# A change to a kernel

A Trainium2 kernel in Tile. Each change is traced through the code before it is run; then its result is given, and at the end why.

## The inputs

From the reference program:

~~~python
D_MODEL = 1024
BATCH = 1
SEQ = 1024
DEPTH = 1
N_META = 16
BLOCK = 128
HEAD_DIM = 64
ROPE_THETA = 10000.0
EPS = 1e-6
NEG_INF = -1e30
SA_HEADS = 8
SA_KV_HEADS = 1
TOPK_MAX = 256
IDX_HEADS = 4
IDX_DIM = 64
SW_HEADS = 8
SW_KV_HEADS = 2
WINDOW = 128
D_FF = 2816
IN_SIZES = (
    SA_HEADS * HEAD_DIM,
    SA_KV_HEADS * HEAD_DIM,
    SA_KV_HEADS * HEAD_DIM,
    IDX_HEADS * IDX_DIM,
    IDX_DIM,
    IDX_HEADS,
    SW_HEADS * HEAD_DIM,
    SW_KV_HEADS * HEAD_DIM,
    SW_KV_HEADS * HEAD_DIM,
    D_MODEL,
    D_MODEL,
)
IN_WIDTH = int(sum(IN_SIZES))
IN_SPLITS = tuple(int(v) for v in np.cumsum(IN_SIZES)[:-1])
kernel_name = "hybrid_dsa_swa_sink_macaron_meta"
_drawn_inputs = setup_inputs
def setup_inputs(seed: int = 0) -> dict:
    key = jax.random.key(seed)
    ks = jax.random.split(key, 20)
    f32 = jnp.float32
    nrm = lambda k, shape, fan_in: jax.random.normal(k, shape, f32) * (fan_in ** -0.5)
    gain = lambda k, shape: 1.0 + 0.01 * jax.random.normal(k, shape, f32)
    L = DEPTH
    return {
        "x": jax.random.normal(ks[0], (BATCH, SEQ, D_MODEL), f32),
        "meta_tokens": jax.random.normal(ks[1], (N_META, D_MODEL), f32),
        "norm_ffn1": gain(ks[2], (L, D_MODEL)),
        "w_ffn1_gate": nrm(ks[3], (L, D_MODEL, D_FF), D_MODEL),
        "w_ffn1_up": nrm(ks[4], (L, D_MODEL, D_FF), D_MODEL),
        "w_ffn1_down": nrm(ks[5], (L, D_FF, D_MODEL), D_FF),
        "norm_mix": gain(ks[6], (L, D_MODEL)),
        "w_in": nrm(ks[7], (L, D_MODEL, IN_WIDTH), D_MODEL),
        "sinks": 0.5 * jax.random.normal(ks[8], (L, SW_HEADS), f32),
        "w_branch_sparse": nrm(ks[9], (L, SA_HEADS * HEAD_DIM, D_MODEL), SA_HEADS * HEAD_DIM),
        "w_branch_swa": nrm(ks[10], (L, SW_HEADS * HEAD_DIM, D_MODEL), SW_HEADS * HEAD_DIM),
        "w_out": nrm(ks[11], (L, D_MODEL, D_MODEL), D_MODEL),
        "norm_ffn2": gain(ks[12], (L, D_MODEL)),
        "w_ffn2_gate": nrm(ks[13], (L, D_MODEL, D_FF), D_MODEL),
        "w_ffn2_up": nrm(ks[14], (L, D_MODEL, D_FF), D_MODEL),
        "w_ffn2_down": nrm(ks[15], (L, D_FF, D_MODEL), D_FF),
        "norm_final": gain(ks[16], (D_MODEL,)),
    }
def setup_inputs(seed=0):
    import zlib
    import numpy as np
    out = dict(_drawn_inputs(seed))
    spreads = {}
    factors = {'norm_ffn1': 8.0, 'norm_mix': 8.0, 'sinks': 8.0, 'norm_ffn2': 8.0, 'norm_final': 5.712}
    for name, (base, spread) in spreads.items():
        noise = np.random.default_rng([zlib.crc32(name.encode()), seed]).standard_normal(out[name].shape)
        drawn = base * np.exp(spread * noise) if base else spread * noise
        out[name] = __import__('jax').numpy.asarray(drawn.astype(out[name].dtype))
    for name, factor in factors.items():
        out[name] = (out[name] * factor).astype(out[name].dtype)
    return out
~~~

## The kernel

This version passes the check below. Parts that the changes do not touch are left out, as marked.

~~~python
import heapq
import re
from contextlib import ExitStack
import numpy as np
import concourse.bass as bass
import concourse.tile as tile
from concourse import mybir
from concourse._compat import with_exitstack
F16 = mybir.dt.float16
F32 = mybir.dt.float32
I32 = mybir.dt.int32
U16 = mybir.dt.uint16
AF = mybir.ActivationFunctionType
ALU = mybir.AluOpType
P = 128
D = 1024
KD = D // P
SEQ = 1024
META = 16
T = META + SEQ
DFF = 2816
NF = DFF // P
# ... lines 23 to 28 left out
EPS = 1e-6
BYTES = {F16: 2, F32: 4, I32: 4, U16: 2}
WS = 256.0
HS = 0.25
HW = (528, 512)
HS0 = (0, 528, 1040)
SUB_ALL = (((0, 272), (272, 528)), ((0, 512),))
SUB_TOK = (((0, 512),), ((0, 512),))
F_GROUPS = ((0, 6), (6, 12), (12, 18), (18, 22))
class View:
    def __init__(self, base, ops, shape, dt):
        self.base, self.ops, self.shape, self.dt = base, ops, tuple(shape), dt
    def _with(self, op, shape, dt=None):
        return View(self.base, self.ops + (op,), shape, dt or self.dt)
    def __getitem__(self, idx):
        ops = self.ops or (("box", idx),)
        shape = np.broadcast_to(np.int8(0), self.shape)[idx].shape
        return View(self.base, ops + (lambda x: x[idx],), shape, self.dt)
    def rearrange(self, pattern, **sizes):
        def groups(text):
            return [(a or b).split() for a, b in re.findall(r"\(([^)]*)\)|(\S+)", text)]
        left, right = (groups(side) for side in pattern.split("->"))
        size = dict(sizes)
        for names, n in zip(left, self.shape):
# ... lines 53 to 56 left out
        shape = [int(np.prod([size[a] for a in names])) for names in right]
        return self._with(lambda x: x.rearrange(pattern, **sizes), shape)
    def bitcast(self, dt):
        n = self.shape[-1] * BYTES[self.dt] // BYTES[dt]
        return self._with(lambda x: x.bitcast(dt), self.shape[:-1] + (n,), dt)
# ... lines 62 to 68 stand in the diff
        res = []
        for i, n in zip(idx, self.base.shape):
            if isinstance(i, int):
                res.append((i % n, i % n + 1))
            elif isinstance(i, slice) and (i.step in (None, 1)):
                a, b, _ = i.indices(n)
                res.append((a, b))
            else:
                res.append((0, n))
        return res
    def get(self):
        x = self.base.real()
        for op in self.ops:
            if not isinstance(op, tuple):
                x = op(x)
        return x
class Lazy(View):
    def __init__(self, shape, dt, make, key, bufs, whole):
        View.__init__(self, self, (), shape, dt)
        self.make, self.key, self.bufs, self.whole = make, key, bufs, whole
        self.made = None
        self.live = False
        self.seen = []
        self.last = self.first = None
    def real(self):
        if self.made is None:
            self.made = self.make()
        return self.made
TABLES = {AF.Sqrt: 0, AF.Silu: 1, AF.Exp: 2, AF.Tanh: 2, AF.Sign: 2}
def overlap(a, b):
    return a is None or b is None or all(x0 < y1 and y0 < x1 for (x0, x1), (y0, y1) in zip(a, b))
class Engine:
    def __init__(self, plan, name, real):
        self.__dict__.update(plan=plan, name=name, real=real)
    def __getattr__(self, op):
        return lambda *a, **k: self.plan.add(self, op, a, k)
class Plan:
    def __init__(self, nc, tc):
        self.nc, self.tc, self.on = nc, tc, False
        for name, real in (("tensor", "PE"), ("vector", "DVE"), ("scalar", "ACT"), ("gpsimd", "POOL"), ("sync", "SP")):
            setattr(self, name, Engine(self, real, getattr(nc, name)))
        self.items, self.old = [], []
        self.shift = 0
    def tile(self, pool, shape, dt, tag, name, bufs, psum=False):
# ... lines 113 to 118 left out
        shape = (outs or ins)[0].shape
# ... lines 120 to 147 left out
    def add(self, engine, op, args, kw):
        if not self.on:
            give = lambda x: x.get() if isinstance(x, View) else x
            return getattr(engine.real, op)(*[give(a) for a in args], **{k: give(v) for k, v in kw.items()})
        outs = [a for a in args[:1]] + [kw[k] for k in ("out", "accum_out") if k in kw]
        ins = list(args[1:]) + [v for k, v in kw.items() if k not in ("out", "accum_out")]
        outs = [o for o in outs if isinstance(o, View)]
        ins = [o for o in ins if isinstance(o, View)]
        i = len(self.items)
        busy, done = self.cost(engine.name, op, outs, ins)
        if engine.name == "ACT" and "accum_out" in kw:
            busy, done = busy + 0.1, done + 0.19
        deps, new = set(), []
        for views, write in ((ins, False), (outs, True)):
# ... lines 162 to 170 stand in the diff
                    b.first = i
                    if b.made is None:
                        new.append(b)
# ... lines 174 to 180 stand in the diff
    def run(self, keep=(), margin=0.25, early=0.0):
        items, names = self.items, ("PE", "DVE", "ACT", "POOL", "SP")
        count = len(items)
        kept = {id(t.base) for t in keep}
        waits = [0] * count
        users = [[] for _ in range(count)]
        ready = [0.0] * count
        dies = [[] for _ in range(count)]
        queues, free = {}, {}
        tiles = {}
        for i, it in enumerate(items):
            for j in it[6]:
                users[j].append(i)
            waits[i] = len(it[6]) + len(it[7])
            for b in it[7]:
                queues.setdefault(b.key, []).append((i, b))
                free.setdefault(b.key, [-early] * b.bufs)
                tiles[id(b)] = b
        for b in {id(b): b for b in self.old + [t.base for t in keep if t.base.made is not None]}.values():
            if b.key in free and free[b.key]:
                free[b.key].pop()
            tiles[id(b)] = b
        for b in tiles.values():
            if id(b) not in kept and b.last is not None:
                dies[b.last].append(b)
        for q in queues.values():
            q.reverse()
        future = {e: [] for e in names}
        now = {e: [] for e in names}
        clock = dict.fromkeys(names, 0.0)
        clock["SP"] = -early
        wire = [-early]
        pool_till, table = 0.0, None
        order, when = [], [0.0] * count
        def settle(i):
            e = items[i][0].name
            heapq.heappush(future[e], (ready[i], items[i][8], i))
        def grant(key):
            q, f = queues.get(key, ()), free[key]
# ... lines 220 to 230 left out
        for key in list(queues):
            grant(key)
        while len(order) < count:
            best = None
            for e in names:
                while future[e] and future[e][0][0] <= clock[e]:
                    _, p, i = heapq.heappop(future[e])
# ... lines 238 to 240 left out
                elif future[e]:
                    t = future[e][0][0]
                else:
                    continue
                if best is None or t < best[0]:
                    best = t, e
            t, e = best
# ... lines 248 to 254 stand in the diff
                    busy, done = busy + 1.3, done + 1.3
            clock[e] = t + busy
            end = t + done
            if e == "POOL" and op != "tensor_copy":
                pool_till = end
            if e == "SP":
                size = done - 2.2
                wire[0] = max(wire[0], t + 1.5) + size
                end = wire[0] + 1.2
            when[i] = t
            order.append(i)
            for j in users[i]:
                f = items[j][0].name
                lag = 0.04 if f == e else 0.07 + (margin if f == "PE" else 0.0)
                at = t if f == e == "PE" else end + lag
                ready[j] = max(ready[j], at)
                waits[j] -= 1
                if not waits[j]:
                    settle(j)
            for b in dies[i]:
                if b.key in free:
                    free[b.key].append(end + 0.1)
                    grant(b.key)
        self.on = False
        self.log = [(when[i], items[i]) for i in order]
        give = lambda x: x.get() if isinstance(x, View) else x
        with self.tc.manual_schedule(engines=ORDERED):
            for i in order:
                engine, op, args, kw = items[i][:4]
                getattr(engine.real, op)(*[give(a) for a in args], **{k: give(v) for k, v in kw.items()})
        for b in tiles.values():
            b.seen, b.first, b.last = [], None, None
        self.items, self.old = [], []
        return max(clock.values())
def blocks_of(subs):
    out = []
    for c0, c1 in subs:
        if (c1 - c0) % P:
            out.append((c0, c0 + META))
            c0 += META
        while c0 < c1:
            out.append((c0, c0 + P))
            c0 += P
    return out
@with_exitstack
def layer_kernel(ctx: ExitStack, tc: tile.TileContext, xT, gains, wgu1, wd1, win, wvi, wbs, wbw, wout,
                 wgu2, wd2, sinks, rope, m_swa0, m_swa, m_sp0, eye, out):
    nc = Plan(tc.nc, tc)
    cst = ctx.enter_context(tc.tile_pool(name="cst", bufs=1))
    big = ctx.enter_context(tc.tile_pool(name="big", bufs=1))
    dram = ctx.enter_context(tc.tile_pool(name="dram", bufs=1, space=bass.MemoryType.DRAM))
    ph = {}
    def new(pool, shape, dt, tag=None, name=None, bufs=1):
        return nc.tile(pool, shape, dt, tag or name, name, bufs, pool is ph.get("ps"))
    def open_phase(name):
        ph["stack"] = ExitStack()
        ph["sb"] = ph["stack"].enter_context(tc.tile_pool(name="sb" + name, bufs=1))
        ph["ps"] = ph["stack"].enter_context(
            tc.tile_pool(name="ps" + name, bufs=1, space=bass.MemoryType.PSUM))
# ... lines 314 to 316 left out
    def hp(shape, dt, name):
        return new(big, shape, dt, tag="hp", name=name, bufs=36)
    def ntmp(name):
        return new(big, [P, 528], F32, tag="nt", name=name, bufs=2)
    def tmp(shape, dt, name):
        return new(big, shape, dt, tag="late", name=name, bufs=8)
    atmp = tmp
    def mcst(shape, dt, name, bufs=1):
        return new(ph["sb"], shape, dt, tag=name, name=name, bufs=bufs)
    def mmps(name):
        return new(ph["ps"], [P, 512], F32, tag="mm", name=name, bufs=3)
    def qkps(name):
        return new(ph["ps"], [P, 512], F32, tag="qk", name=name, bufs=2)
    def trps(name):
        if not ph["mix"]:
            return new(ph["ps"], [P, ph["S"], 512], F32, tag="w", name=name, bufs=8 // ph["S"])[:, 0, :]
        return new(ph["ps"], [P, 512], F32, tag="tr", name=name, bufs=2)
    def small(w, name):
        pool = cst if name.startswith("n_") else ph["sb"]
        return new(pool, [P, w], F32, tag=name, name=name, bufs=2)
    def ptile(name):
# ... lines 338 to 352 stand in the diff
        st = new(big, [P, 1024], F32, tag="wst", name="wst", bufs=2)
        nc.sync.dma_start(st[:, :n], src)
        return st
    def split_w(sp, st, n):
        nc.scalar.activation(sp[:, 0, :n], st[:, :n], AF.Copy, scale=WS)
        nc.vector.scalar_tensor_tensor(sp[:, 1, :n], st[:, :n], WS, sp[:, 0, :n],
                                       op0=ALU.mult, op1=ALU.subtract)
    def wsp_tile():
        return new(big, [P, 2, 1024], F16, tag="wsp", name="wsp", bufs=4)
    def load_w(src, n, st=None):
        if st is None:
            st = load_raw(src, n)
        sp = wsp_tile()
        nc.shift = -300
        split_w(sp, st, n)
        nc.shift = 0
        return sp
    def mm3(ps, w, wcols, xt, xcols, start, stop):
        nc.tensor.matmul(ps, w[:, 0, wcols], xt[:, 0, xcols], start=start, stop=False)
        nc.tensor.matmul(ps, w[:, 0, wcols], xt[:, 1, xcols], start=False, stop=False)
        nc.tensor.matmul(ps, w[:, 1, wcols], xt[:, 0, xcols], start=False, stop=stop)
# ... lines 374 to 377 left out
    def square_into(k, hk, acc):
        w = hk.shape[1]
        if k == 0:
            nc.scalar.activation(acc[:, :w], hk, AF.Square)
        else:
            sq = ntmp("sq")
            nc.scalar.activation(sq[:, :w], hk, AF.Square)
            nc.vector.tensor_add(acc[:, :w], acc[:, :w], sq[:, :w])
    def new_acc():
        return new(big, [P, 528], F32, tag="acc", name="acc", bufs=2)
    def norm_stats(acc, subs):
        bl = blocks_of(subs)
        nb = len(bl)
        ps = trps("nsum")
        for j, (b0, _) in enumerate(bl):
            nc.tensor.matmul(ps[:, j:j + 1], acc[:, b0:b0 + P], ones, start=True, stop=True)
        a = small(8, "n_a")
        nc.vector.tensor_scalar(a[:, :nb], ps[:, :nb], 1.0 / D, EPS, op0=ALU.mult, op1=ALU.add)
        r = small(8, "n_r")
# ... lines 397 to 407 stand in the diff
        for s0, s1 in subs:
            ps = trps("nbc")
            for j, (b0, b1) in enumerate(bl):
                if s0 <= b0 < s1:
                    nc.tensor.matmul(ps[:, b0 - s0:b1 - s0], r[:, j:j + 1].to_broadcast([P, P]),
                                     ident[:, :b1 - b0], start=True, stop=True)
            res.append((s0, s1, ps))
        return res
    def fpage(shape, dt, name):
        return new(ph["sb"], shape, dt, tag="fp", name=name, bufs=19)
    def ftmp(name):
        return new(ph["sb"], [P, 528], F32, tag="ft", name=name, bufs=6)
    def fbtmp(name):
        return new(ph["sb"], [P, 528], F32, tag="fb", name=name, bufs=5)
    def wide(name):
        return new(ph["ps"], [P, ph["S"], 512], F32, tag="w", name=name, bufs=8 // ph["S"])
    def norm_u(r, hs, gi, subs, keep=False, saved=None):
        width = hs[0].shape[1]
        u = [hp([P, 2, width], F16, "u") for _ in range(KD)]
        rb = hp([P, width], F32, "rb") if keep else None
        for s0, s1, ps in norm_bcast(r, subs):
            w = s1 - s0
            for k in (range(KD) if saved is None else (0, 4, 1, 5, 2, 6, 3, 7)):
                if saved is not None and k % 4 < 2:
                    t = saved[k] = ftmp("un")
                else:
                    t = ntmp("un")
                nc.vector.scalar_tensor_tensor(t[:, :w], hs[k][:, s0:s1], g_all[:, gi, k:k + 1], ps[:, :w],
                                               op0=ALU.mult, op1=ALU.mult)
                nc.scalar.activation(u[k][:, 0, s0:s1], t[:, :w], AF.Copy)
                nc.vector.tensor_sub(u[k][:, 1, s0:s1], t[:, :w], u[k][:, 0, s0:s1])
            if keep:
                nc.scalar.activation(rb[:, s0:s1], ps[:, :w], AF.Copy)
        return (u, rb) if keep else u
    def ffn(u, rb, hs, gi, wgu, wd, other_half, passes, saved, before_passes):
        S = ph["S"]
        wa = hs[0][0].shape[1] // S
        wb = 512 // S
        va = lambda t: t[:, :S * wa].rearrange("p (s w) -> p s w", s=S)
        vb = lambda t: t[:, :512].rearrange("p (s w) -> p s w", s=S)
        def split_x(dst, src):
            nc.scalar.activation(dst[:, 0, :], src, AF.Copy)
            nc.vector.tensor_sub(dst[:, 1, :], src, dst[:, 0, :])
# ... lines 451 to 460 left out
        made = [0]
# ... lines 462 to 467 left out
                proj(ps[:, s, :c1 - c0], w, tiles, c0, c1)
        def pview(ps, x):
            return ps[:, :, :wa] if x == 0 else ps[:, 0:1, :512]
        def tview(t, x):
# ... lines 472 to 478 stand in the diff
                    weights[0] = wide_weights(*jobs[0][1:3])
                    fetch(1)
                    t_blocks.extend(make_t())
                for i in range(2):
                    pg = wide("pg")
                    plain(pg, ws[2 * i], u[x], x)
                    s = fbtmp("silu")
                    nc.scalar.activation(tview(s, x), pview(pg, x), AF.Silu, scale=1.0 / WS)
                    if (x, i) == (0, 1):
                        other_half()
                    pu = wide("pu")
                    plain(pu, ws[2 * i + 1], u[x], x)
                    nc.vector.scalar_tensor_tensor(tview(s, x), pview(pu, x), HS / WS, tview(s, x),
                                                   op0=ALU.mult, op1=ALU.mult)
                    vals[2 * i + x] = s
            return vals
        def combine(a1, b1, a2, b2, t1):
            nc.gpsimd.tensor_sub(vb(t1), vb(b1), va(a1)[:, :, :wb])
            nc.gpsimd.tensor_sub(vb(b1), vb(b2), vb(b1))
            nc.gpsimd.tensor_sub(va(a1)[:, :, :wb], vb(b2), vb(t1))
            nc.gpsimd.tensor_sub(va(a2), va(a2), va(a1))
            return t1, a1, b1, a2
        WT = (512, S * wa, 512, S * wa)
# ... lines 502 to 517 left out
                for lst, t, n in zip(res, combine(*tiles, ftmp("t1")), WT):
# ... lines 519 to 531 left out
        def sums(s1, s2, s3, s4, a11, a12, a21, a22):
            nc.vector.tensor_add(s1, a21, a22)
            nc.vector.tensor_sub(s2, s1, a11)
            nc.vector.tensor_sub(s3, a11, a21)
            nc.vector.tensor_sub(s4, a12, s2)
        def parts_of(x1, x2, x3, x4, n):
            return (x1, 0), (x1, n), (x2, 0), (x2, n), (x3, 0), (x3, n), (x4, 0)
        def high(sp, st, n):
            nc.scalar.activation(sp[:, 0, :n], st[:, :n], AF.Copy, scale=WS)
        def low(sp, st, n):
            nc.vector.scalar_tensor_tensor(sp[:, 1, :n], st[:, :n], WS, sp[:, 0, :n],
                                           op0=ALU.mult, op1=ALU.subtract)
        def sum_tiles():
            return [new(ph["sb"], [P, 1024], F32, tag="wS", name=n_, bufs=2) for n_ in ("sa", "sb")]
        def late_tiles():
            return (new(ph["sb"], [P, 2, 1024], F16, tag="ws", name="x3", bufs=2),
                    new(ph["sb"], [P, 2, 512], F16, tag="w4", name="x4", bufs=2))
# ... lines 549 to 562 left out
        weights, fetched = {}, {}
        def fetch(i):
            if i < len(jobs):
                n = 2 * jobs[i][3]
                fetched[i] = [load_raw(src, n) for src in jobs[i][1:3]]
        def prepare(i):
# ... lines 569 to 572 left out
            r1, r2 = fetched.pop(i)
            x1, x2 = wsp_tile(), wsp_tile()
            sa, sb = sum_tiles()
            x3, x4 = late_tiles()
# ... lines 577 to 595 left out
        def pump(t):
            while todo and t > 0:
                cost, step = todo.pop(0)
                step()
                t -= cost
        def drain():
            pump(1e9)
        def fast(weights, blocks, order):
            a11, a12, s2, s3, s1, s4, a22 = weights
            b11, b21, b22, t1, t2, t3, t4 = blocks
# ... lines 606 to 612 stand in the diff
                bank, w, tiles, stride, n, start = what[name]
                if bank not in banks:
                    banks[bank] = wide(bank)
                ps = banks[bank]
                product(ps, *w, tiles, stride, n, start, True)
                pump(share)
                yield name, ps[:, :, :n]
            drain()
        UP = ("p1", "p6", "p7", "p5", "c11", "p74", "p53")
        DOWN = ("p1", "p7", "p5", "p6", "c11", "p74", "p53")
        turn = [0]
        def joint(blocks, order):
            i = turn[0]
            turn[0] += 1
            own = prepare(i + 1)
            todo.extend(own[:7] + tail[:4] + own[7:10] + tail[4:] + own[10:])
            tail.clear()
            return fast(weights.pop(i), blocks, order)
        def half_products(m, blocks, first, done):
            make = fbtmp if m else ftmp
            for what, ps in joint(blocks, UP):
                if what == "p1":
                    base = fbtmp("base")
# ... lines 636 to 640 left out
                elif what == "p7":
                    c22 = make("c22")
                    nc.vector.tensor_add(vb(c22), ps, va(base)[:, :, :wb])
                elif what == "p5":
                    nc.vector.tensor_add(vb(c22), ps, vb(c22))
                    done(3, c22, vb(c22))
                elif what == "p74":
                    c21 = make("c21")
                    nc.vector.tensor_add(va(c21), ps, va(base))
                    done(2, c21, va(c21))
                else:
# ... lines 652 to 657 stand in the diff
                t = ftmp("g11")
                nc.scalar.activation(va(t), ps, AF.Silu, scale=1.0 / WS)
                gates[0] = (t, va(t))
            def done(i, t, v):
                if i == 1:
                    c = ftmp("g12")
                    nc.scalar.activation(vb(c), v, AF.Silu, scale=1.0 / WS)
                    gates[1] = (c, vb(c))
                else:
                    nc.scalar.activation(v, v, AF.Silu, scale=1.0 / WS)
                    gates[i] = (t, v)
            half_products(0, blocks, first, done)
            return gates
        def up_part(blocks, gates):
            def done(i, v):
                g = gates[i][1]
                nc.vector.scalar_tensor_tensor(g, v, HS / WS, g, op0=ALU.mult, op1=ALU.mult)
            half_products(1, blocks, lambda ps: done(0, ps), lambda i, t, v: done(i, v))
            return [g[0] for g in gates]
        def add_down(d, x, ps, w, src=None):
# ... lines 678 to 680 left out
        def fast_down(d, blocks):
            for what, ps in joint(blocks, DOWN):
                if what == "p1":
                    base = fbtmp("base")
# ... lines 685 to 696 left out
        jobs = []
        for f0, f1 in F_GROUPS:
            for f in range(f0, f1, 2):
                if f:
                    jobs.append(("u", wgu[2 * f + 1], wgu[2 * f + 3], 512))
                if f == f1 - 2 and f1 < NF or f0 < f < f1 - 2 or f == f0 < f1 - 2:
                    jobs.append(("g", wgu[2 * f + 4], wgu[2 * f + 6], 512))
            n = (f1 - f0) // 2 * P
            if f1 < NF:
                for d in range(0, KD, 2):
                    o = 2 * f0 * P
                    jobs.append(("d", wd[d // 2][:, o:o + 2 * n], wd[d // 2][:, o + 2 * n:o + 4 * n], n))
        def split_later(lst, t, x, when=None):
            dst = new_hid(x)
            lst.append(dst)
            n = dst.shape[2]
# ... lines 713 to 719 stand in the diff
                last = f1 == NF
                made[0] = 0
                hid = []
                down = [[] for _ in range(7)]
                for f in range(f0, f1, 2):
                    if f:
                        vals = up_part(blocks, gates)
                    for i, c in enumerate((vals[0], vals[2], vals[3])):
                        split_later(down[i], c, i // 2)
                    if last:
                        extra = []
                        split_later(extra, vals[1], 1)
                        hid += [[down[0][-1], extra[0]], [down[1][-1], down[2][-1]]]
                        if f == NF - 2:
                            drain()
                    else:
                        spare = (ftmp if f == 0 else fbtmp)("t1")
                        quads = vals
                        todo.append((0, lambda: combine(*quads, spare)))
# ... lines 739 to 745 stand in the diff
        before_passes()
        ready = None
        for x, subs, done in passes:
            c0, c1 = subs[0][0], subs[-1][1]
            full = c1 - c0 == hs[x][0].shape[1]
            acc = new_acc()
            for d in range(KD):
                nd = (f1 - f0) * P
                w = load_w(wd[d // 2][:, 2 * f0 * P + d % 2 * nd:2 * f0 * P + (d % 2 + 1) * nd], nd)
                if ph["mix"]:
# ... lines 756 to 773 left out
                else:
                    pv, hv = ps[:, 0, :c1 - c0], hs[x][d][:, c0:c1]
                    proj(pv, w, [t[x] for t in hid], c0, c1)
                nc.vector.scalar_tensor_tensor(hv, pv, DS, hv, op0=ALU.mult, op1=ALU.add)
                square_into(d, hs[x][d][:, c0:c1], acc[:, c0:])
                if d == 0:
                    warm = small(1, "n_warm")
                    nc.scalar.activation(warm, acc[:, c0:c0 + 1], AF.Sqrt)
                if ready and d == 0:
                    r = norm_stats(*ready[:2])
                if ready and d == 1:
# ... lines 785 to 808 stand in the diff
        u2.append(norm_u(r, h[x], 1, SUB_ALL[x]))
        for k in range(KD):
            nc.sync.dma_start(hsp[k][:, HS0[x]:HS0[x + 1]], h[x][k])
    def to_mix():
# ... lines 813 to 820 stand in the diff
            t = hp([P, HW[x]], F32, "cs")
            nc.sync.dma_start(t, rope[i][:, HS0[x]:HS0[x + 1]])
            lst.append(t)
    msk0 = mcst([P, META + P], F32, "msk0")
# ... lines 825 to 833 left out
    def rope_split(w1, w2, x, subs):
        ys = [tmp([P, 2, 528], F16, "ry") for _ in range(2)]
        o = subs[0][0]
        for c0, c1 in subs:
            w = c1 - c0
            p1 = mmps("rp1")
# ... lines 840 to 842 left out
            for y, a, b, op in ((ys[0], p1, p2, ALU.subtract), (ys[1], p2, p1, ALU.add)):
                t1 = tmp([P, 528], F32, "rt1")
# ... lines 845 to 853 left out
        for half in range(2):
# ... lines 855 to 860 left out
        for half in range(2):
# ... lines 862 to 868 left out
        c0 = META if x == 0 else 0
# ... lines 870 to 920 left out
        step = -(-w // (n * 16)) * 16
# ... lines 922 to 937 left out
        for c0, c1 in pieces(w):
# ... lines 939 to 984 left out
        key = st("key")
        nc.vector.tensor_scalar(key, d, 1, 31, op0=ALU.bitwise_xor, op1=ALU.logical_shift_left)
# ... lines 987 to 1003 left out
        half = key.bitcast(U16).rearrange("p (n t) -> p n t", t=2)
        low, carry = st("low", F32), st("car", F32)
        nc.vector.tensor_tensor(out=low, in0=half[:, :, 0], in1=cnt, op=ALU.add)
        nc.vector.tensor_scalar(carry, low, 65536.0, None, op0=ALU.is_ge)
# ... lines 1008 to 1037 left out
    def mm_pv(ps, pt, po, v, start, stop=False):
# ... lines 1039 to 1044 left out
        of = o.rearrange("p h d -> p (h d)")
        ps = trps("otr")
# ... lines 1047 to 1055 left out
        c0 = 0 if b == 0 else META + P * (b - 1)
        c1 = META + P * (b + 1)
# ... lines 1058 to 1084 left out
        first = True
# ... lines 1086 to 1145 left out
        c0 = META if x == 0 else 0
# ... lines 1147 to 1149 left out
        pb = mmps("p_br")
# ... lines 1151 to 1166 left out
        first = 4 * x
        scores((first, first + 1))
        half = q_groups((x,), 4, 1)
# ... lines 1170 to 1192 left out
        gt, pb = gated(x, gw, bw, oT_s[x])
# ... lines 1194 to 1201 left out
        c0 = META if x == 0 else HS0[1]
# ... lines 1203 to 1212 left out
    def ffn2_norm(x, acc):
        u, rb = norm_u(norm_stats(acc, SUB_TOK[x]), h2[x], 2, SUB_TOK[x], keep=True, saved=saved2 if x else None)
        u3.append(u)
        rb3.append(rb)
    h2, u3, rb3, saved2 = [[]], [], [], {}
    mT0 = []
    acc = new_acc()
# ... lines 1220 to 1243 left out
    select(6, kth[6])
    sparse_block(6, qa, oT_s[1])
    for d in range(6, 8):
        sparse_merge(0, d, mT0)
    project_out(0, 0, 4, mT0, acc)
# ... lines 1249 to 1255 stand in the diff
            ffn2_norm(0, acc)
# ... lines 1257 to 1266 stand in the diff
        for k in range(KD):
            t = ftmp("yo")
            nc.vector.scalar_tensor_tensor(t[:, :w], h2[x][k][:, c0:c1], g_all[:, 3, k:k + 1], ps[:, :w],
                                           op0=ALU.mult, op1=ALU.mult)
            nc.sync.dma_start(out[k * P:(k + 1) * P, 512 * x + c0:512 * x + c1], t[:, :w])
# ... lines 1272 to 1280 stand in the diff
    def chunks(w):
        kin, n = w.shape
        return np.ascontiguousarray(w.reshape(kin // P, P, n // P, P).transpose(2, 1, 0, 3)).reshape(
            n // P, P, kin)
    xT = np.concatenate([a["meta_tokens"], a["x"][0]], axis=0).T
    r = {"xT": np.ascontiguousarray(xT).reshape(KD, P, T)}
    g = np.stack([a["norm_ffn1"][0], a["norm_mix"][0], a["norm_ffn2"][0], a["norm_final"]])
    r["gains"] = np.ascontiguousarray(g.reshape(4, KD, P).transpose(2, 0, 1))
# ... lines 1289 to 1291 left out
    def down(n):
        c = chunks(a[f"w_ffn{n}_down"][0])
        c = c.reshape(KD // 2, 2, P, NF, P)
        parts = []
# ... lines 1296 to 1299 left out
        return np.ascontiguousarray(np.concatenate(parts, axis=2)).reshape(KD // 2, P, 2 * DFF)
# ... lines 1301 to 1304 left out
    qa, ka, va, qi, ki, wi, qs, ks, vs, ga, gb = [w[:, off[i]:off[i + 1]] for i in range(11)]
# ... lines 1306 to 1336 left out
def kernel(**inputs):
# ... lines 1338 to 1342 left out
    for name in _ORDER:
        arr = np.ascontiguousarray(r[name])
        arrays[f"in_{name}_dram"] = arr
        args.append(nc.dram_tensor(f"in_{name}_dram", arr.shape, mybir.dt.from_np(arr.dtype),
                                   kind="ExternalInput").ap())
    args.append(nc.dram_tensor("out_0_dram", (D, SEQ), F32, kind="ExternalOutput").ap())
# ... lines 1349 to 1353 left out
~~~

## The check

Each version is built for the chip and then run in the instruction-level simulator with its race detector on. The run must end, and the outputs must be finite and agree with the reference within bounds. A version can fail by a data race, a semaphore race, a deadlock, NaN or inf, wrong values, a read of memory that it has not written, or a refusal by the build. The simulator fills memory that was never written with NaN and refuses most reads of bytes that still belong to an earlier tile. Tile gives a tile its slot at its first write; tiles of one tag take their slots in the order in which the code first writes them, while other ready work may be reordered; a deadlock over slots is found when the kernel is built.

## Change 1, to the kernel above

~~~diff
--- before.py
+++ after.py
@@ -62,7 +62,7 @@
     def to_broadcast(self, shape):
         return self._with(lambda x: x.to_broadcast(shape), shape)
     def box(self):
-        if self.base.whole or not self.ops or not isinstance(self.ops[0], tuple):
+        if not self.ops or not isinstance(self.ops[0], tuple):
             return None
         idx = self.ops[0][1]
         idx = [i for i in (idx if isinstance(idx, tuple) else (idx,)) if i is not None]
@@ -162,9 +162,10 @@
             for v in views:
                 b, box = v.base, v.box()
                 for j, other, wrote in b.seen:
-                    if (write or wrote) and j != i and overlap(box, other):
+                    if (write or wrote) and j != i and (overlap(box, other) or b.whole and not (
+                            engine.name == "PE" == self.items[j][0].name)):
                         deps.add(j)
-                if write and box is None:
+                if write and (box is None or b.whole and engine.name != "PE"):
                     b.seen = []
                 b.seen.append((i, box, write))
                 if b.first is None:
@@ -174,7 +175,7 @@
                     else:
                         self.old.append(b)
                 b.last = i
-        shared = sum(v.dt == F32 and not v.base.whole for v in ins) > 1 and not any(v.base.whole for v in ins)
+        shared = sum(v.shape[1:] != (1,) for v in ins) > 1 and not any(v.base.whole for v in ins)
         self.items.append((engine, op, args, kw, busy, done, deps, new, i + self.shift, shared))
     def start(self):
         self.on = True
@@ -248,7 +249,7 @@
             i = heapq.heappop(now[e])[1] if now[e] else heapq.heappop(future[e])[2]
             engine, op, args, kw, busy, done, deps, new, _, shared = items[i]
             if e == "DVE" and shared and pool_till > t:
-                busy, done = busy + 0.4, done + 0.4
+                busy, done = busy + 0.5, done + 0.5
             elif e == "ACT" and len(args) > 2 and args[2] in TABLES:
                 if TABLES[args[2]] != table:
                     table = TABLES[args[2]]
@@ -338,15 +339,15 @@
         return new(ph["sb"], [P, T], F32, tag="P", name=name, bufs=3)
     open_phase("ffn1")
     ph["S"] = 2
+    nc.start()
     h = [[hp([P, HW[x]], F32, "h") for _ in range(KD)] for x in range(2)]
-    def load_h(x):
-        for k in range(KD):
-            nc.sync.dma_start(h[x][k], xT[k][:, HS0[x]:HS0[x + 1]])
-    load_h(0)
+    CUT = 272
+    for k in range(KD):
+        nc.sync.dma_start(h[0][k][:, :CUT], xT[k][:, :CUT])
+    g_all = new(cst, [P, 4, KD], F32, name="g_all")
+    nc.sync.dma_start(g_all, gains)
     ident = new(cst, [P, P], F32, name="ident")
     nc.sync.dma_start(ident, eye)
-    g_all = new(cst, [P, 4, KD], F32, name="g_all")
-    nc.sync.dma_start(g_all, gains)
     ones = new(cst, [P, 1], F32, name="ones")
     nc.vector.memset(ones, 1.0)
     def load_raw(src, n):
@@ -397,11 +398,12 @@
         nc.scalar.activation(r[:, :nb], a[:, :nb], AF.Sqrt)
         nc.vector.reciprocal(r[:, :nb], r[:, :nb])
         e = small(8, "n_e")
-        nc.vector.tensor_mul(e[:, :nb], r[:, :nb], r[:, :nb])
-        nc.vector.tensor_mul(e[:, :nb], e[:, :nb], a[:, :nb])
-        nc.vector.tensor_scalar(e[:, :nb], e[:, :nb], -0.5, 1.5, op0=ALU.mult, op1=ALU.add)
-        nc.vector.tensor_mul(r[:, :nb], r[:, :nb], e[:, :nb])
+        newton(r[:, :nb], e[:, :nb], a[:, :nb])
         return r
+    def newton(r, e, a):
+        nc.vector.scalar_tensor_tensor(e, r, -0.5, r, op0=ALU.mult, op1=ALU.mult)
+        nc.vector.tensor_mul(e, e, a)
+        nc.vector.scalar_tensor_tensor(r, e, 1.5, r, op0=ALU.add, op1=ALU.mult)
     def norm_bcast(r, subs):
         bl = blocks_of(subs)
         res = []
@@ -472,7 +474,7 @@
             return va(t) if x == 0 else t[:, None, :512]
         t_blocks = []
         def plain_pair(f):
-            ws = [load_w(wgu[2 * f + i], 1024, raws.pop(0) if raws else None) for i in range(4)]
+            ws = [pre.pop(0) if pre else load_w(wgu[2 * f + i], 1024) for i in range(4)]
             vals = [None] * 4
             for x in range(2):
                 if x == 1:
@@ -606,7 +608,7 @@
             what = {"p1": ("pa", a11, b11, wa, wa, True), "p6": ("pb", s2, t2, wa, wa, True),
                     "p7": ("pc", s3, t3, wb, wb, True), "p5": ("pd", s1, t1, wb, wb, True),
                     "c11": ("pa", a12, b21, wa, wa, False), "p74": ("pc", a22, t4, wa, wa, False),
-                    "p53": ("pd", s4, b22, wb, wb, False)}
+                    "p53": ("pd", s4, b22, wb, wb, False), "p3": ("pb", s4, b22, wb, wb, True)}
             banks = {}
             share = sum(c for c, _ in todo) / len(order)
             for name in order:
@@ -652,6 +654,32 @@
                     c12 = va(base)[:, :, :wb]
                     nc.vector.tensor_add(c12, ps, c12)
                     done(1, base, c12)
+        def first_products(m, blocks, first, done):
+            for what, ps in joint(blocks, FIRST):
+                if what == "p1":
+                    base = fbtmp("base")
+                    nc.scalar.activation(va(base), ps, AF.Copy)
+                elif what == "p3":
+                    c12 = ftmp("c12")
+                    nc.scalar.activation(vb(c12), ps, AF.Copy)
+                elif what == "c11":
+                    first(ps)
+                elif what == "p7":
+                    c22 = ftmp("c22")
+                    nc.vector.tensor_add(vb(c22), ps, va(base)[:, :, :wb])
+                elif what == "p5":
+                    nc.vector.tensor_add(vb(c22), ps, vb(c22))
+                    nc.vector.tensor_add(vb(c12), ps, vb(c12))
+                elif what == "p6":
+                    nc.vector.tensor_add(vb(c22), ps[:, :, :wb], vb(c22))
+                    done(3, c22, vb(c22))
+                    nc.vector.tensor_add(va(base), ps, va(base))
+                    nc.vector.tensor_add(vb(c12), va(base)[:, :, :wb], vb(c12))
+                    done(1, c12, vb(c12))
+                else:
+                    c21 = ftmp("c21")
+                    nc.vector.tensor_add(va(c21), ps, va(base))
+                    done(2, c21, va(c21))
         def gate_part(blocks):
             gates = [None] * 4
             def first(ps):
@@ -713,7 +741,129 @@
             when = todo if when is None else when
             when.append((0, lambda: nc.scalar.activation(dst[:, 0, :], t[:, :n], AF.Copy)))
             when.append((0.7, lambda: nc.vector.tensor_sub(dst[:, 1, :], t[:, :n], dst[:, 0, :])))
-        vals = plain_pair(0)
+        def first_pair():
+            sl = ((0, 0, 272), (0, 272, 528), (1, 0, 512))
+            width = [c1 - c0 for _, c0, c1 in sl]
+            acc = [new_acc(), new_acc()]
+            u = [[hp([P, 2, HW[x]], F16, "u") for _ in range(KD)] for x in range(2)]
+            un = [[hp([P, 528], F32, "tu") if k < 4 else tmp([P, 528], F32, "tu") for k in range(KD)], []]
+            vals = [None] * 4
+            sp = [wsp_tile() for _ in range(4)]
+            r_, a_, rb, sums_ = {}, {}, {}, {}
+            def squares(s):
+                x, c0, c1 = sl[s]
+                for k in range(KD):
+                    t = (acc[x][:, c0:c1] if k == 0 else (ntmp if k % 2 else fbtmp)("sq")[:, :width[s]])
+                    nc.scalar.activation(t, hs[x][k][:, c0:c1], AF.Square)
+                    if k:
+                        nc.vector.tensor_add(acc[x][:, c0:c1], acc[x][:, c0:c1], t)
+            def nblocks(s):
+                x, c0, c1 = sl[s]
+                return blocks_of(((c0, c1),))
+            def norm(s):
+                x, c0, c1 = sl[s]
+                ps = wide("nsb")
+                bl = nblocks(s)
+                n = len(bl)
+                for j, (b0, _) in enumerate(bl):
+                    nc.tensor.matmul(ps[:, 0, j:j + 1], acc[x][:, b0:b0 + P], ones, start=True, stop=True)
+                a, r, e = (small(8, t)[:, :n] for t in ("n_a", "n_r", "n_e"))
+                nc.vector.tensor_scalar(a, ps[:, 0, :n], 1.0 / D, EPS, op0=ALU.mult, op1=ALU.add)
+                nc.scalar.activation(r, a, AF.Sqrt)
+                nc.vector.reciprocal(r, r)
+                newton(r, e, a)
+                for j, (b0, b1) in enumerate(bl):
+                    nc.tensor.matmul(ps[:, 1, b0 - c0:b1 - c0], r[:, j:j + 1].to_broadcast([P, P]),
+                                     ident[:, :b1 - b0], start=True, stop=True)
+                rb[s] = ps[:, 1, :c1 - c0]
+            def norm_part(s, k):
+                x, c0, c1 = sl[s]
+                if x and len(un[1]) <= k:
+                    raise IndexError(k)
+                t = un[x][k][:, c0:c1]
+                nc.vector.scalar_tensor_tensor(t, hs[x][k][:, c0:c1], g_all[:, gi, k:k + 1], rb[s],
+                                               op0=ALU.mult, op1=ALU.mult)
+                nc.scalar.activation(u[x][k][:, 0, c0:c1], t, AF.Copy)
+                nc.vector.tensor_sub(u[x][k][:, 1, c0:c1], t, u[x][k][:, 0, c0:c1])
+            def weight(i):
+                split_w(sp[i], raws[i], 1024)
+            def matmuls(s, order):
+                x, c0, c1 = sl[s]
+                ps = [wide("pw") for _ in range(2)]
+                for k in order:
+                    for i in range(4):
+                        mm3(ps[i // 2][:, i % 2, :width[s]], sp[i], slice(k * P, (k + 1) * P), u[x][k],
+                            slice(c0, c1), k == order[0], k == order[-1])
+                for i in range(2):
+                    j = 2 * i + x
+                    if vals[j] is None:
+                        vals[j] = fbtmp("silu")
+                    v = vals[j][:, c0:c1]
+                    nc.scalar.activation(v, ps[i][:, 0, :width[s]], AF.Silu, scale=1.0 / WS)
+                    nc.vector.scalar_tensor_tensor(v, ps[i][:, 1, :width[s]], HS / WS, v, op0=ALU.mult, op1=ALU.mult)
+            squares(0)
+            norm(0)
+            weight(0)
+            for k in range(KD):
+                norm_part(0, k)
+                if k in (1, 3, 5):
+                    weight((k + 1) // 2)
+                if k == 4:
+                    squares(1)
+            norm(1)
+            matmuls(0, tuple(range(KD)))
+            for k in range(KD):
+                norm_part(1, k)
+                if k == 2:
+                    squares(2)
+            norm(2)
+            matmuls(1, tuple(range(KD)))
+            order = (0, 4, 1, 5, 2, 6, 3, 7)
+            un[1] = [tmp([P, 528], F32, "tu") if k < 4 else ftmp("tu") for k in range(KD)]
+            for k in order:
+                norm_part(2, k)
+            matmuls(2, order)
+            r1, r2 = load_raw(jobs[0][1], 1024), load_raw(jobs[0][2], 1024)
+            x1a, x1b = (fpage([P, 2, 512], F16, "x1") for _ in range(2))
+            x2 = wsp_tile()
+            sa, sb = sum_tiles()
+            x3, x4 = late_tiles()
+            lo, hi = slice(0, 512), slice(512, 1024)
+            weights[0] = ((x1a, 0), (x1b, 0)) + parts_of(x2, x2, x3, x4, 512)[2:]
+            for x1, half in ((x1a, lo), (x1b, hi)):
+                high(x1, r1[:, half], 512), low(x1, r1[:, half], 512)
+            sums(sb[:, lo], sa[:, lo], sa[:, hi], sb[:, hi], r1[:, lo], r1[:, hi], r2[:, lo], r2[:, hi])
+            for dst, t, n in ((x3, sb, 1024), (x2, sa, 1024), (x4, r2[:, hi], 512)):
+                high(dst, t, n), low(dst, t, n)
+            tb = [[None] * 4 for _ in range(4)]
+            for i in range(4):
+                t1 = ftmp("t1")
+                a1, b1, a2, b2 = un[0][i], un[1][i], un[0][i + 4], un[1][i + 4]
+                combine(a1, b1, a2, b2, t1)
+                for j, t in enumerate((t1, a1, b1, a2)):
+                    tb[j][i] = fpage([P, 2, WT[j]], F16, "tb")
+                for j, t in ((0, t1), (2, b1), (1, a1), (3, a2)):
+                    split_x(tb[j][i], t[:, :WT[j]])
+            fetch(1)
+            return vals, u, tb
+        def first_gate(blocks):
+            gates = [None] * 4
+            def first(ps):
+                t = ftmp("g11")
+                nc.scalar.activation(va(t), ps, AF.Silu, scale=1.0 / WS)
+                gates[0] = (t, va(t))
+            def done(i, t, v):
+                nc.scalar.activation(v, v, AF.Silu, scale=1.0 / WS)
+                gates[i] = (t, v)
+            first_products(0, blocks, first, done)
+            return gates
+        FIRST = ("p1", "p3", "c11", "p7", "p5", "p6", "p74")
+        parts = [gate_part]
+        if u is None:
+            vals, u, t_blocks = first_pair()
+            parts = [first_gate]
+        else:
+            vals = plain_pair(0)
         blocks = (u[0][:4], u[0][4:], u[1][4:]) + tuple(t_blocks)
         with tc.manual_schedule(engines=ORDERED):
             for f0, f1 in F_GROUPS:
@@ -739,7 +889,11 @@
                         for i, t in ((0, spare), (2, vals[1]), (1, vals[0]), (3, vals[2])):
                             split_later(down[3 + i], t, i % 2 ^ 1, tail)
                     if f < NF - 2:
-                        gates = gate_part(blocks)
+                        gates = (parts.pop() if parts else gate_part)(blocks)
+                        if nc.on:
+                            nc.run(keep=hs[0] + hs[1] + u[0] + u[1][4:] + sum(t_blocks, []) + [ident, ones, g_all]
+                                   + [t for t, _ in gates] + [t for t, _ in weights[1]] + fetched[2]
+                                   + sum(down, []))
                 if not last:
                     for d in range(0, KD, 2):
                         fast_down(d, down)
@@ -785,24 +939,15 @@
                     ready[2](r)
             ready = acc, subs, done
         return acc
-    u1, rb1 = [], []
-    def ffn1_norm(x):
-        acc = new_acc() if x == 0 else acc_b
-        for k in range(KD if x == 0 else 0):
-            square_into(k, h[x][k], acc)
-        u, rb = norm_u(norm_stats(acc, SUB_ALL[x]), h[x], 0, SUB_ALL[x], keep=True, saved=saved1 if x else None)
-        u1.append(u)
-        rb1.append(rb)
-    saved1 = {}
-    raws = [load_raw(wgu1[i], 1024) for i in range(2)]
-    load_h(1)
-    ffn1_norm(0)
-    acc_b = new_acc()
+    raws = [load_raw(wgu1[0], 1024)]
     for k in range(KD):
-        sq = acc_b if k == 0 else ftmp("sq")
-        nc.gpsimd.tensor_mul(sq[:, :512], h[1][k], h[1][k])
-        if k:
-            nc.gpsimd.tensor_add(acc_b[:, :512], acc_b[:, :512], sq[:, :512])
+        nc.sync.dma_start(h[0][k][:, CUT:], xT[k][:, CUT:HS0[1]])
+    raws.append(load_raw(wgu1[1], 1024))
+    for i in (2, 3):
+        raws.append(new(ph["sb"], [P, 1024], F32, tag="wS", name="wst", bufs=2))
+        nc.sync.dma_start(raws[i], wgu1[i])
+    for k in range(KD):
+        nc.sync.dma_start(h[1][k], xT[k][:, HS0[1]:])
     u2 = []
     hsp = new(dram, [KD, P, T], F32, name="hspill")
     def mix_norm(x, r):
@@ -813,8 +958,8 @@
         close_phase()
         open_phase("mix")
         nc.start()
-    acc = ffn(u1, rb1, h, 0, wgu1, wd1, lambda: ffn1_norm(1),
-              ((0, SUB_ALL[0], lambda r: mix_norm(0, r)), (1, SUB_ALL[1], None)), saved1, to_mix)
+    acc = ffn(None, None, h, 0, wgu1, wd1, None,
+              ((0, SUB_ALL[0], lambda r: mix_norm(0, r)), (1, SUB_ALL[1], None)), None, to_mix)
     cos, sin = [], []
     for lst, i in ((cos, 0), (sin, 1)):
         for x in range(2):
@@ -1249,7 +1394,7 @@
     select(7, kth[7])
     sparse_block(7, qa, oT_s[1])
     project_out(0, 4, 8, mT0, acc)
-    mT1 = []
+    mT1, pre = [], []
     for d in range(KD):
         sparse_merge(1, d, mT1)
         if d == 3:
@@ -1257,10 +1402,12 @@
     h2.append([])
     acc = new_acc()
     project_out(1, 0, 8, mT1, acc)
-    nc.run(early=6.0, keep=h2[0] + h2[1] + u3[0] + rb3 + [acc])
+    pre += [load_w(wgu2[i], 1024) for i in range(2)]
+    nc.run(early=6.0, keep=pre + h2[0] + h2[1] + u3[0] + rb3 + [acc])
     close_phase()
     open_phase("ffn2")
     ph["S"] = 1
+    nc.start()
     def write_out(x, c0, c1, r):
         (s0, s1, ps), = norm_bcast(r, ((c0, c1),))
         w = c1 - c0
@@ -1272,9 +1419,10 @@
     def last_pass(x, c0, c1):
         return x, ((c0, c1),), lambda r: write_out(x, c0, c1, r)
     passes = [last_pass(0, 0, 512), last_pass(1, 0, 512)]
-    acc = ffn(u3, rb3, h2, 2, wgu2, wd2, lambda: ffn2_norm(1, acc), passes, saved2, lambda: None)
+    acc = ffn(u3, rb3, h2, 2, wgu2, wd2, lambda: ffn2_norm(1, acc), passes, saved2, nc.start)
     x, subs, done = passes[-1]
     done(norm_stats(acc, subs))
+    nc.run(early=6.0)
     close_phase()
 def _layout(inputs):
     a = {k: np.ascontiguousarray(v) for k, v in inputs.items()}
~~~

### Trace

1. The diff, in its order.
- `box`: `whole` tiles (presumably the PSUM ones) now get real boxes.
- `add`: PE-PE pairs on a whole tile depend only on overlap; every other pair on it always depends.
- `shared` and the 0.4 to 0.5 penalty: cost model only.
- Start: `nc.start()` comes before the `h` loads; `h[0]` is loaded in column halves 0:272 and 272:528; `g_all` precedes `ident`.
- `newton` replaces four DVE operations.
- `plain_pair` takes `pre`; `what` gains `p3` in bank `pb`.
- `first_products`, `first_pair`, `first_gate` are new, on tags hp, late, ft, fb, wsp, wS, ws, w4, fp, w among others.
- A mid-`ffn` `nc.run` with a keep list.
- `ffn1_norm` goes; `raws[2:4]` use tag wS. Two `pre` weights load in the mix phase; ffn2 is planned in two runs.

2. Dependencies on whole tiles. Can an ACT or DVE access slip past a PE write? The test is `overlap(box, other) or b.whole and not (PE and PE)`, so any non-PE access depends on all recorded writes. A non-PE write clears `seen` only after taking those dependencies. That closes it for mixed pairs.

3. PE-PE pairs. Where the output slice within one accumulation is the same, the matmuls chain. Disjoint columns of one bank no longer chain. The Trainium skill's PSUM page says a `first_mm` matmul clears the written bits of the whole 2 KiB bank on its quadrants, so two groups open at once in one bank and quadrant cannot both use `first_mm`. Where does that matter?
- `norm`: each column or block is one matmul with start and stop, and clearing bits leaves data alone. Safe.
- `matmuls`: `ps[i // 2][:, i % 2, :width[s]]` gives the four groups four separate banks. Safe.
- `fast`: `p74` (wa = 264) follows `p7` (wb = 256) in `pc`; the slices start at the same column, so they overlap and chain. Columns 256:264 have cleared bits and are overwritten.
- Non-mix `trps` returns `[:, 0, :]`; later slices keep that first box, so those still chain.
- The mix phase: `trps`, `qkps` and `mmps` give plain tiles. `mm_pv(ps, pt, po, v, start, stop=False)` and its callers, with `first = True`, are largely left out. If several multi-matmul groups share a bank in separate columns, the planner could interleave them. Among ready work the heap orders by `items[i][8]`, mostly program order, which limits this without forbidding it. This stays an unresolved possibility.

4. `newton`: e = (r·-0.5)·r, then e·a, then r = (e+1.5)·r. That equals r(1.5 - 0.5·a·r²), as before. DVE-only on small SBUF tiles. Equal.

5. First norm. `sl` = (0,0,272), (0,272,528), (1,0,512). `blocks_of(((0,272),))` gives (0,16), (16,144), (144,272). The first lhsT is `acc[:, 0:128]`, inside 0:272, which `squares(0)` wrote. The second slice gives (272,400), (400,528); the third four blocks. Does any read touch unwritten `acc`? The ends are 272, 528 and 512, so no. `h[0][k][:, CUT:]` is issued after `raws[0]` but is planned before `squares(1)` reads it; the boxes touch at 272 and the read overlaps its own write.

6. `un[1]` starts empty; can `norm_part(2, k)` see it so? It is assigned directly before that loop, and `norm_part(1, k)` has x = 0. Closed.

7. Slots.
- hp, 36: 16 `h`, 16 `u`, 4 `tu`: exactly 36.
- late, 8: `un[0][4:]` and `un[1][:4]`: exactly 8; 528·4 = 2112 bytes, the same as the `ry` tile's.
- ft, 6: four `tu`, then `t1` in turn. With i = 0 and 1 taking the two free slots, each `t1` dies after its split, and `un[1][4]` after its own combine. Later `spare`, c12, g11, c22, c21 make five.
- fb, 5: `sq` tiles come and go; vals[0] and vals[2], then three passing `sq`, then vals[1] and vals[3]; `base` is the fifth. `grant` serves code order, and code order fits.
- w, S = 2, 4 tiles: nsb, nsb, pw, pw, nsb, pw, pw, pw, pw; each dies before it blocks the next. The gate opens pa, pb, pc, pd: four.
- wsp, 4: four `sp`; `x2` follows after their matmuls; `prepare(1)` takes two more.
- wst, 2: raws 0 and 1, r1 and r2, then fetches in pairs. wS, 2: raws 2 and 3, then sa and sb.
- fp, 19: x1a, x1b and 16 `tb` make 18.
No cycle appears.

8. Weights. `fast` unpacks a11, a12, s2, s3, s1, s4, a22. `weights[0]` is x1a, x1b, then (x2,0), (x2,512), (x3,0), (x3,512), (x4,0). `sums(sb lo, sa lo, sa hi, sb hi, ...)` puts s2,s3 in sa and s1,s4 in sb; x2 is split from sa, x3 from sb, x4 from r2's high half. The order matches.

9. `combine`: t1 = b1 - a1, b1 = b2 - b1, a1 = b2 - t1, a2 = a2 - a1, returned as t1, a1, b1, a2. The code splits `(0, t1), (2, b1), (1, a1), (3, a2)` into `tb[j]`, with widths 512, 512, 528, 528. The operands are SBUF tiles, legal for GpSimd. Matches.

10. `first_products`. p1 to base; p3 = s4·b22 to c12; c22 = p7 + p1 + p5 + p6; base = p1 + p6; c12 = p3 + p5 + base; c21 = (p7 plus a22·t4) + base. The older order gives c12 = p1 + p6 + (p5 + s4·b22), c22 = p1 + p6 + p7 + p5 and the same c21. Does p6 with start=True in `pb` overwrite p3 too early? ACT's read of p3 precedes it in `seen`, and a PE write against an ACT read depends. `done(3, c22)` is called after its last add. Equal.

11. The mid-run keep list. Which tiles live on? `fast` ends in `drain()`, and `joint` put `tail` into `todo`, so the spare and vals have been read. Remaining: h, u[0], u[1][4:], t blocks, gates, weights[1], fetched[2], down, and ident, ones, g_all. All are named; u[1][:4] is not in `blocks`. For ffn2 the same names apply; `acc` and `rb3` end with the second half's norm and `make_t`. `prepare` is partly left out, so its registration of `weights[1]` and `fetched[2]` is not visible.

12. `nc.run` enters `manual_schedule` inside the outer `with tc.manual_schedule`. Does nesting hold? The outer block emits nothing real before it while the plan is on. The builder's handling is not shown, so no verdict rests on it.

13. `pre`: assigned with `mT1` before ffn2 reads it; ffn1 now takes `first_pair` since `u is None`. Its two wsp tiles are in `keep=pre + ...`, and in the ffn2 plan they count through `self.old`. Two more loads fill wsp's four. `before_passes = nc.start` opens the last plan, which `nc.run(early=6.0)` emits before `close_phase()`. Closed.

14. Weighing. No printed line gives a certain fault. The riskiest new access in view is p6 restarting `pb` over p3, closed by the whole-tile dependency rule. The remaining risk is the PE reordering of step 3 within shared mix-phase banks; nested scheduling is a smaller one. The forecast is a pass, with wrong values as the main alternative.

Verdict before the run: it passes the check (chance of passing: 66 in 100).

### Result

The version deadlocked.

~~~text
DeadlockException: Deadlock detected!
Tile wsp_8556 (needed by I-8557, InstActivation from kernel.py::285) is waiting for a slot of tag 'wsp' (without tag= or offset=, a tile's tag is its name) of pool 'big' (bufs=4); all of that tag's slots are held by wsp_8274, wsp_8302, wsp_8408, wsp_8470.
Tile ps_s_8512 (needed by I-8513, InstMatmult from kernel.py::285) is waiting for a slot of tag 'qk' of pool 'psmix' (bufs=2); all of that tag's slots are held by ps_s_8500, ps_s_8504.
Tile wst_8576 (needed by I-8577, InstDMACopy from kernel.py::285) is waiting for a slot of tag 'wst' (without tag= or offset=, a tile's tag is its name) of pool 'big' (bufs=2); all of that tag's slots are held by wst_8436, wst_8506.
If the tiles on a line above must be live at the same time, raise bufs= for their tag or give some of them another tag.
  line 1497, in kernel: with tile.TileContext(nc) as tc:
~~~

## Trying a fix

The message names three waits in the mix phase. Matmul I-8513 needs a `qk` slot for `ps_s_8512`; `ps_s_8500` and `ps_s_8504` hold both. Activation I-8557 lacks a `wsp` slot and DMA I-8577 a `wst` slot, both later in the emitted order. The plan emits I-8513 only after it has counted one `qk` tile dead, so an access of that tile likely stands later. `run` allows this: `dies[b.last]` frees a tile when its highest-numbered item is picked, yet two reads get no edge, since `add` asks `write or wrote`, and may be picked in reverse. The change's new PE edges and `shared` costs likely reversed such a pair; the slip is older. A repair must free a slot after every access. Counting accesses in `run` covers all tags and adds no edges between reads.

~~~diff
--- before.py
+++ after.py
@@ -187,5 +187,6 @@
         users = [[] for _ in range(count)]
         ready = [0.0] * count
-        dies = [[] for _ in range(count)]
+        touch = [[] for _ in range(count)]
+        left = {}
         queues, free = {}, {}
         tiles = {}
@@ -194,4 +195,8 @@
                 users[j].append(i)
             waits[i] = len(it[6]) + len(it[7])
+            views = [v for v in list(it[2]) + list(it[3].values()) if isinstance(v, View)]
+            touch[i] = list({id(v.base): v.base for v in views}.values())
+            for b in touch[i]:
+                left[id(b)] = left.get(id(b), 0) + 1
             for b in it[7]:
                 queues.setdefault(b.key, []).append((i, b))
@@ -202,7 +207,4 @@
                 free[b.key].pop()
             tiles[id(b)] = b
-        for b in tiles.values():
-            if id(b) not in kept and b.last is not None:
-                dies[b.last].append(b)
         for q in queues.values():
             q.reverse()
@@ -273,6 +275,7 @@
                 if not waits[j]:
                     settle(j)
-            for b in dies[i]:
-                if b.key in free:
+            for b in touch[i]:
+                left[id(b)] -= 1
+                if not left[id(b)] and id(b) not in kept and b.key in free:
                     free[b.key].append(end + 0.1)
                     grant(b.key)
~~~

A slot is now granted only after every planned access of its old tile stands earlier in the emitted order, so no engine's queue can hold the releasing access behind the wait. Granting stays in code order, and picking items in code order still frees each slot, so the planner should not stall. The order shifts. The left-out `grant` may hide another cause, and the unchained PE writes to disjoint columns of one bank may still interleave in the mix phase. Chance of passing: 62 in 100.

The patched version deadlocked.

~~~text
DeadlockException: Deadlock detected!
Tile wsp_8556 (needed by I-8557, InstActivation from kernel.py::288) is waiting for a slot of tag 'wsp' (without tag= or offset=, a tile's tag is its name) of pool 'big' (bufs=4); all of that tag's slots are held by wsp_8274, wsp_8302, wsp_8408, wsp_8470.
Tile ps_s_8512 (needed by I-8513, InstMatmult from kernel.py::288) is waiting for a slot of tag 'qk' of pool 'psmix' (bufs=2); all of that tag's slots are held by ps_s_8500, ps_s_8504.
Tile wst_8576 (needed by I-8577, InstDMACopy from kernel.py::288) is waiting for a slot of tag 'wst' (without tag= or offset=, a tile's tag is its name) of pool 'big' (bufs=2); all of that tag's slots are held by wst_8436, wst_8506.
If the tiles on a line above must be live at the same time, raise bufs= for their tag or give some of them another tag.
  line 1500, in kernel: with tile.TileContext(nc) as tc:
~~~

### A second try, on top of the first

The run shows that the first try's cause was wrong: the message keeps every tile, holder and number, so releases counted over all accesses changed nothing. The fault is at the grant. A new tile waits for its slot only through `new`, which `add` fills for the item that sets `b.first`. Formerly `box` gave whole tiles None, so every later PE write chained behind that item. Now a matmul on disjoint columns has no edge to it and may be emitted before the grant. Likely so here: the matmul I-8513 creates `ps_s_8512` while `ps_s_8500` and `ps_s_8504` hold `qk`'s two slots, their release standing later; `wsp_8556` and `wst_8576` then stall too. A repair must put every access behind `b.first`. SBUF tiles written in boxes have the same gap, so the edge covers all unmade tiles.

~~~diff
--- before.py
+++ after.py
@@ -175,4 +175,6 @@
                     else:
                         self.old.append(b)
+                if b.made is None and b.first != i:
+                    deps.add(b.first)
                 b.last = i
         shared = sum(v.shape[1:] != (1,) for v in ins) > 1 and not any(v.base.whole for v in ins)
~~~

Every access of a new tile now follows the item that waited for the grant, so no tile can be created ahead of its planned slot. The edges point backward, so they form no cycle. Disjoint matmuls stay free of each other after the first one. Remaining risks are the accumulation groups that share a PSUM bank, since later groups may still interleave, and the nested `manual_schedule`, whose handling is not printed. Chance of passing: 77 in 100.

The patched version passed the check.

The run confirms that the edge to `b.first` removes the deadlock; it was not run on a chip. It cures the planner's order, and it also puts an access of a disjoint part of a new tile behind the first access. The edge was run only together with the release count, so the run does not show whether the release count is needed.

The first try guessed at left-out readers. Its "emits I-8513 only after it has counted one `qk` tile dead" is false: an item outside `new` needs no grant. For the same reason its "so no engine's queue can hold the releasing access behind the wait" did not follow: such an item could still be emitted before its tile's grant. "The change's new PE edges" is wrong too: PE pairs lost edges.

## Why change 1 failed

The rule comes from the code: `run` makes an item wait for a slot only when its own `new` list names the tile (`len(it[6]) + len(it[7])`), and `add` puts a tile there once, at the item that sets `b.first`. Each other access waits only if its dependencies lead back to that item.

Before the change a PSUM tile's box was None, so each PE write to it followed the earlier ones and the first write led. The code that writes the `qk` tiles and the body of `grant` are left out, so which matmul of `ps_s_8512` ran ahead is inferred from the message and from the patch that passed.

On a chip. The build stops while the instructions are being ordered, so no program exists and nothing reaches a chip.

The trace in hindsight. Step 7 went wrong: "`grant` serves code order, and code order fits", then "No cycle appears". It counted ffn1 slots in program order and assumed that `run` emits an order in which those counts hold. It counted no `qk` tile of the mix phase. No step asked which items wait for a grant.

Step 1's "every other pair on it always depends" is too wide: the test `(write or wrote)` leaves two reads unordered. That early release through `dies[b.last]` is a real gap, but closing it alone left the same deadlock.

Step 3 held the key fact, that disjoint PE writes no longer chain, but pursued only accumulation bits. Asking there whether a second write to a fresh tile still follows `b.first` would have found the fault. Step 2's closure covers data dependencies only, not slots.

Step 14 therefore ranked the wrong risks. The patched version passes without an edge between two disjoint PE writes that both come after the first, and without touching the nesting doubted in step 12. The counts of 36, 8 and 18 hold on recount.

To carry over. When a change to a planner that allots slots removes ordering between accesses to one tile, check that every access still follows the item that waits for the grant, and that the slot is freed only after all users are placed, not just the last in program order.
